# A change to a kernel

A Trainium2 kernel in Tile. Each change is traced through the code before it is run; then its result is given, and at the end why.

## The inputs

From the reference program:

~~~python
D_MODEL = 1024
BATCH = 1
SEQ = 256
DEPTH = 2
N_MIXERS = 4
RMS_EPS = 1e-6
ROPE_THETA = 500000.0
ROPE_FRACTION = 4
A_HEADS = 8
A_HEAD_DIM = D_MODEL // A_HEADS
MOBA_BLOCK = 256
MOBA_TOPK = 3
MOBA_QCHUNK = 16
B_HEADS = 8
B_HEAD_DIM = D_MODEL // (2 * B_HEADS)
B_QBLOCK = 128
SUBLN_EPS = 1e-5
C_WIDTH = D_MODEL
C_BLOCKS = 8
C_BLOCK_DIM = C_WIDTH // C_BLOCKS
C_CONV = 4
LRU_C = 8.0
D_HEADS = 4
D_QK_DIM = D_MODEL // D_HEADS
D_V_DIM = 2 * D_QK_DIM
RET_CHUNK = 128
RET_THETA = 10000.0
GN_EPS = 1e-5
D_FF = 2816
FFN_CONV = 3
kernel_name = "hybrid_moba_diffattn_rglru_retention_trunk"
~~~

The reference program's inputs, by name, type and shape:

~~~text
x: float32 [1, 256, 1024]
norm_mix_g: float32 [2, 1024]
norm_ffn_g: float32 [2, 1024]
norm_final_g: float32 [1024]
a_w_in: float32 [1, 1024, 3072]
a_w_out: float32 [1, 1024, 1024]
b_w_in: float32 [1, 1024, 3072]
b_w_out: float32 [1, 1024, 1024]
b_lam_q1: float32 [1, 64]
b_lam_k1: float32 [1, 64]
b_lam_q2: float32 [1, 64]
b_lam_k2: float32 [1, 64]
b_subln_g: float32 [1, 128]
c_w_in: float32 [0, 1024, 2048]
c_conv_w: float32 [0, 4, 1024]
c_conv_b: float32 [0, 1024]
c_w_a: float32 [0, 8, 128, 128]
c_b_a: float32 [0, 8, 128]
c_w_x: float32 [0, 8, 128, 128]
c_b_x: float32 [0, 8, 128]
c_lambda: float32 [0, 1024]
c_w_out: float32 [0, 1024, 1024]
d_w_in: float32 [0, 1024, 6144]
d_gn_g: float32 [0, 2048]
d_w_out: float32 [0, 2048, 1024]
ffn_w_in: float32 [2, 1024, 5632]
ffn_conv_w: float32 [2, 3, 2816]
ffn_conv_b: float32 [2, 2816]
ffn_w_out: float32 [2, 2816, 1024]
~~~

## The kernel

This version passes the check below.

~~~python
import math
from contextlib import ExitStack, nullcontext
import concourse.bass as bass
import concourse.tile as tile
from concourse import mybir
from concourse._compat import with_exitstack
from concourse.masks import make_identity
F32 = mybir.dt.float32
F32R = mybir.dt.float32r
AF = mybir.ActivationFunctionType
ALU = mybir.AluOpType
PSUM = bass.MemoryType.PSUM
D = 1024
S = 256
NT = S // 128
KT = D // 128
DEPTH = 2
D_FF = 2816
NP = D_FF // 256
RMS_EPS = 1e-6
SUBLN_EPS = 1e-5
LAM_INIT = 0.8 - 0.6 * math.exp(-0.3)
NEG = -1e30
CH = 2048
PER_LAYER = 16 + 3 * NP
ROT = (16, 8)
PRE = 9
CUT = 640
SMALL = 2 * S + 8 * DEPTH * NP + 1 + 256
PLAN = {
    "catch": (1, 6, 16, 0, 11, 16, 2, 3, 19, 20),
    0: {
        "scores": (5.73, 5.535, 6.805, 6.87, 9.75, 9.895, 11.1, 11.4),
        "weigh": (5.735, 7.24, 7.05, 7.115, 10.09, 9.94, 11.69, 12.155),
        "trans_p": (6.2, 7.37, 8.05, 8.12, 11.175, 11.355, 11.97, 12.825),
        "av": (9.54, 8.495, 12.93, 12.97),
        "tables": 44,
    },
    1: {
        "scores": (6.59, 6.92, 7.005, 7.565, 9.72, 10.15, 10.615, 11.02),
        "weigh": (6.59, 7.14, 7.265, 7.895, 9.96, 10.28, 11.63, 12.44),
        "trans_p": (7.465, 8.26, 8.225, 8.645, 10.75, 11.025, 12.255, 12.53),
        "av": (9.66, 8.725, 12.555, 12.525),
        "trans_o": (10.37, 9.68, 13.62, 13.63),
        "tables": 33,
    },
    "pump": (16, 12),
    "norm_mix": (6, 8),
    "norm_ffn": (17, 18),
    "norm_1": (0, 4),
    "norm_2": (21, 23),
    "turn": (10, 16),
}
@with_exitstack
def tile_trunk(
    ctx: ExitStack,
    tc: tile.TileContext,
    x: bass.AP,
    xt: bass.AP,
    wts: bass.AP,
    gains: bass.AP,
    xgain: bass.AP,
    small: bass.AP,
    rope: bass.AP,
    out: bass.AP,
):
    nc = tc.nc
    const = ctx.enter_context(tc.tile_pool(name="const", bufs=1))
    apool = ctx.enter_context(tc.tile_pool(name="apool", bufs=8))
    wpool = ctx.enter_context(tc.tile_pool(name="wpool", bufs=5))
    work = ctx.enter_context(tc.tile_pool(name="work", bufs=2))
    psum = ctx.enter_context(tc.tile_pool(name="psum", bufs=4, space=PSUM))
    def acc():
        return psum.tile([128, 512], F32, name="acc")
    def wk():
        return psum.tile([128, 512], F32, name="wk")
    def arena(shape, dt=F32):
        t = apool.tile([128, 1024], F32, name="arena")
        n = 1
        for s in shape:
            n *= s
        t = t[:, :n]
        if dt != F32:
            t = t.bitcast(dt)
        letters = "abcd"[:len(shape)]
        pat = f"p ({' '.join(letters)}) -> p {' '.join(letters)}"
        return t.rearrange(pat, **{c: s for c, s in zip(letters[:-1], shape[:-1])})
    h = [const.tile([128, D], F32, name=f"h{t}") for t in range(NT)]
    g_tiles = {}
    def load_h():
        for t in range(NT):
            nc.sync.dma_start(h[t], x[t * 128:(t + 1) * 128])
    def load_gain(i):
        g_tiles[i] = work.tile([128, D], F32, name="gain", bufs=1)
        nc.sync.dma_start(g_tiles[i], bass.AP(tensor=gains.tensor, offset=gains.offset + i * D,
                                              ap=[[0, 128], [1, D]]))
    xg = const.tile([128, DEPTH * KT + S], F32, name="xg")
    gT = xg[:, :DEPTH * KT].rearrange("p (l k) -> p l k", l=DEPTH)
    xts = [arena([4, S]) for i in range(2)]
    def x_tile(k):
        return xts[k // 4][:, k % 4] if k else xg[:, DEPTH * KT:]
    def load_xt(engine, k, n):
        engine.dma_start(xts[k // 4][:, k % 4:k % 4 + n], xt[:, k:k + n])
    nc.scalar.dma_start(xg, xgain)
    load_xt(nc.scalar, 1, 1)
    idle = work.tile([128, D], F32, name="junk", bufs=1)[:, :640].bitcast(F32R)
    nc.vector.memset(idle.bitcast(F32), 0.0)
    cm05 = const.tile([128, 4], F32, name="cm05")
    nc.gpsimd.memset(cm05, -0.5)
    warm = const.tile([128, 4], F32, name="warm")
    nc.scalar.activation(warm, cm05, AF.Exp)
    ident = const.tile([128, 128], F32, name="ident")
    make_identity(nc, ident)
    small_t = const.tile([128, SMALL], F32, name="small")
    tab = small_t[:, :2 * S].rearrange("p (i q) -> p i q", i=2)
    conv_t = small_t[:, 2 * S:2 * S + 8 * DEPTH * NP].rearrange("p (l b w) -> p l b w", l=DEPTH, w=4)
    sub_t = small_t[:, SMALL - 257:SMALL - 256]
    lam_t = small_t[:, SMALL - 256:].rearrange("p (i e) -> p i e", i=4)
    raws, WH, WL = {}, {}, {}
    n_chunks = DEPTH * PER_LAYER
    state = {"dma": 0, "split": 0}
    def dma_upto(n):
        while state["dma"] <= min(n, n_chunks - 1):
            c = state["dma"]
            r = wpool.tile([128, CH], F32, name=f"raw{c}", tag="raw", bufs=3)
            if c < 2:
                for i in range(4):
                    k = 4 * c + i
                    if k in (2, 4, 6):
                        load_xt(nc.sync, k, 2)
                    nc.sync.dma_start(r[:, i * 512:(i + 1) * 512], wts[c, :, i * 512:(i + 1) * 512])
            else:
                nc.sync.dma_start(r, wts[c])
            if c == 3:
                load_h()
                nc.sync.dma_start(small_t, small)
            raws[c] = r
            state["dma"] += 1
    behind = {}
    def after(engine):
        return tc.issue_after(behind[engine].ins) if engine in behind else nullcontext()
    pieces = [(c, i * 512, 512) for c in range(2) for i in range(4)]
    pieces += [(c, i * 1024, 1024) for c in range(2, n_chunks) for i in range(2)]
    def split_next():
        c, s, n = pieces[state["split"]]
        if s == 0:
            dma_upto(c)
            WH[c] = wpool.tile([128, CH], F32R, name=f"wh{c}", tag="wh")
            WL[c] = wpool.tile([128, CH], F32R, name=f"wl{c}", tag="wl")
        r = raws[c][:, s:s + n]
        hi, lo = WH[c][:, s:s + n], WL[c][:, s:s + n]
        with after("act"):
            nc.scalar.copy(hi, r)
        with after("dve"):
            nc.vector.tensor_tensor(lo, r, hi.bitcast(F32), op=ALU.subtract)
        state["split"] += 1
        if s + n == CH:
            raws.pop(c)
            dma_upto(c + 3)
    def split_upto(n):
        while state["split"] < min(n + 4, len(pieces)):
            split_next()
    def pump(c):
        return [(PLAN["pump"][0], lambda: split_upto(2 * c + 1)), (PLAN["pump"][1], lambda: split_upto(2 * c + 2))]
    dma_upto(1)
    mask = const.tile([128, 384], F32, name="mask")
    nc.gpsimd.memset(mask, 0.0)
    for s in (0, 256):
        nc.gpsimd.affine_select(out=mask[:, s:s + 128], in_=mask[:, s:s + 128],
                                compare_op=ALU.is_ge, fill=NEG, base=0,
                                pattern=[[-1, 128]], channel_multiplier=1)
    swap = [const.tile([128, 2, S], F32, name=f"swap{i}") for i in range(2)]
    for w in swap:
        nc.gpsimd.memset(w, 0.0)
    swapped = []
    nlam = const.tile([128, 1], F32, name="nlam")
    gs = const.tile([128, 1], F32, name="gs")
    def lam_setup():
        lp = work.tile([128, 64], F32, name="lp", bufs=1)
        ls = work.tile([128, 2], F32, name="ls", bufs=1)
        for i in range(2):
            nc.vector.tensor_tensor(lp, lam_t[:, 2 * i], lam_t[:, 2 * i + 1], op=ALU.mult)
            nc.vector.reduce_sum(ls[:, i:i + 1], lp, axis=mybir.AxisListType.X)
        le = work.tile([128, 2], F32, name="le", bufs=1)
        nc.scalar.activation(le, ls, AF.Exp)
        nc.vector.scalar_tensor_tensor(nlam, le[:, 1:2], -LAM_INIT, le[:, 0:1],
                                       op0=ALU.add, op1=ALU.subtract)
        nc.vector.tensor_scalar(gs, sub_t, 1.0 - LAM_INIT, None, op0=ALU.mult)
    xx = const.tile([128, KT, 2, NT, 128], F32R, name="xx")
    xh = xx[:, :, 0].rearrange("p k t q -> p t k q")
    xl = xx[:, :, 1].rearrange("p k t q -> p t k q")
    st = {}
    def cols(i):
        return slice(i * 512, (i + 1) * 512)
    def start_norm(t):
        st[t] = (work.tile([128, D], F32, name="hn"), work.tile([128, 4], F32, name="st"))
    def stats(t, i):
        junk = work.tile([128, D], F32, name="junk", bufs=1)[:, cols(i)]
        return nc.scalar.activation(junk, h[t][:, cols(i)], AF.Square, scale=1.0 / 32.0,
                             accum_out=st[t][1][:, i:i + 1])
    def rstd(t):
        s = st[t][1]
        r = nc.vector.scalar_tensor_tensor(s[:, 2:3], s[:, 0:1], RMS_EPS, s[:, 1:2],
                                       op0=ALU.add, op1=ALU.add)
        nc.gpsimd.tensor_tensor(s[:, 3:4], s[:, 2:3], cm05[:, 0:1], op=ALU.pow)
        return r
    def normalise(t, gi):
        rstd(t)
        for i in range(2):
            r = nc.vector.scalar_tensor_tensor(st[t][0][:, cols(i)], h[t][:, cols(i)], st[t][1][:, 3:4],
                                           g_tiles[gi][:, cols(i)], op0=ALU.mult, op1=ALU.mult)
        return r
    def hold(t, a, v):
        if t == 1 and state["split"] > 16:
            behind["act"], behind["dve"] = a, v
    def norm_t(t, i):
        p = wk()
        for k in range(4):
            nc.tensor.transpose(p[:, k * 128:(k + 1) * 128],
                                st[t][0][:, (4 * i + k) * 128:(4 * i + k + 1) * 128], ident)
        p = p.rearrange("p (k q) -> p k q", k=4)
        ks = slice(4 * i, 4 * i + 4)
        a = nc.scalar.copy(xh[:, t, ks], p)
        v = nc.vector.tensor_tensor(xl[:, t, ks], p, xh[:, t, ks].bitcast(F32), op=ALU.subtract)
        hold(t, a, v)
    def gain_t(t, i, layer, parts=((0, 1, 2, 3),)):
        for ks in parts:
            p = wk()
            for k in ks:
                nc.tensor.transpose(p[:, k * 128:(k + 1) * 128],
                                    h[t][:, (4 * i + k) * 128:(4 * i + k + 1) * 128], ident)
            for k in ks:
                a = nc.scalar.activation(xh[:, t, 4 * i + k], p[:, k * 128:(k + 1) * 128], AF.Copy,
                                         scale=gT[:, layer, 4 * i + k:4 * i + k + 1])
            for k in ks:
                v = nc.vector.scalar_tensor_tensor(xl[:, t, 4 * i + k], p[:, k * 128:(k + 1) * 128],
                                                   gT[:, layer, 4 * i + k:4 * i + k + 1],
                                                   xh[:, t, 4 * i + k].bitcast(F32),
                                                   op0=ALU.mult, op1=ALU.subtract)
        hold(t, a, v)
    def prep_x(k, engine=None):
        src, g = x_tile(k), gT[:, 0, k:k + 1]
        hi, lo = (xx[:, k, i].rearrange("p t q -> p (t q)") for i in range(2))
        if engine is nc.vector:
            nc.vector.tensor_scalar(hi, src, g, None, op0=ALU.mult)
        else:
            nc.scalar.activation(hi, src, AF.Copy, scale=g)
        nc.vector.scalar_tensor_tensor(lo, src, g, hi.bitcast(F32), op0=ALU.mult, op1=ALU.subtract)
    def mm(o, l, r, start, stop):
        return lambda: nc.tensor.matmul(o, l() if callable(l) else l, r() if callable(r) else r,
                                        start=start, stop=stop)
    def passes(n, lh, ll, rh, rl):
        return ([(k, lh, rh) for k in range(n)] + [(k, lh, rl) for k in range(n)]
                + [(k, ll, rh) for k in range(n)])
    def run(main, smalls=(), unit=1):
        n = len(main)
        at = {}
        for pos, f in smalls:
            at.setdefault(min(pos * unit, n), []).append(f)
        for i in range(n + 1):
            for f in at.get(i, []):
                f()
            if i < n:
                main[i]()
    def proj(o, c0, t):
        r = []
        for c in (c0, c0 + 1):
            for k in (0, 2):
                r += proj_part(o, c, 4 * (c - c0), k, t, c == c0 and k == 0, c > c0 and k == 2)
        return r
    def proj_part(o, c, kt, k0, t, first, last):
        r = []
        for ph in range(3):
            for k in (k0, k0 + 1):
                l = (xh, xh, xl)[ph][:, t, kt + k]
                w = (WH, WL, WH)[ph]
                r.append(mm(o, l, lambda w=w, k=k: w[c][:, k * 512:(k + 1) * 512], first and ph == 0 and k == k0,
                            last and ph == 2 and k == k0 + 1))
        return r
    def mixer(layer, base):
        hd = 128 if layer == 0 else 64
        half = ROT[layer]
        scale = hd ** -0.5
        fill = {}
        tr = {}
        vs = {}
        pt = {}
        oT = {}
        def load_tab():
            nc.sync.dma_start(tab, rope[layer])
        if layer:
            load_tab()
        def tables():
            p = wk()
            for t in range(NT):
                nc.tensor.transpose(p[:, t * 128:(t + 1) * 128],
                                    st[t][1][:, 3:4].to_broadcast([128, 128]), ident)
            for i in range(2):
                nc.vector.tensor_tensor(tab[:, i], p[:, :S], tab[:, i], op=ALU.mult)
        def evac_qk(p, kind, hf, j):
            if j == 0:
                tr[kind, hf] = arena([4, S])
            q = tr[kind, hf][:, 2 * j:2 * j + 2]
            pv = p.rearrange("p (n q) -> p n q", n=2)
            w = swap[len(swapped) % 2]
            swapped.append(w)
            for o in range(0, 128, hd):
                for a, b in ((o, o + 32), (o + 32, o)):
                    nc.scalar.copy(w[a:a + half], pv[b:b + half])
            n = 128 - hd + 32 + half
            nc.vector.tensor_tensor(q, pv, tab[:, 0, None].to_broadcast([128, 2, S]), op=ALU.mult)
            nc.vector.tensor_tensor(w[:n], w[:n], tab[:n, 1, None].to_broadcast([n, 2, S]), op=ALU.mult)
            nc.vector.tensor_tensor(q[:n], q[:n], w[:n], op=ALU.add)
        def evac_v(p, hf, t):
            if t == 0:
                vs[hf] = arena([NT, 512])
            nc.scalar.activation(vs[hf][:, t], p, AF.Copy, scale=st[t][1][:, 3:4])
        maps = 1 if layer == 0 else 2
        probs = {}
        def scores(hh):
            hf, hl = divmod(hh, 4)
            q, k = tr["q", hf], tr["k", hf]
            es = []
            sm = work.tile([128, 4, 2 * maps], F32, name="smx", bufs=3)
            for m in range(maps):
                r = slice(m * hd, (m + 1) * hd) if maps == 2 else slice(0, 128)
                p = wk()
                for b, (tq, tk) in enumerate(((0, 0), (1, 0), (1, 1))):
                    nc.tensor.matmul(p[:, b * 128:(b + 1) * 128], q[r, hl, tq * 128:(tq + 1) * 128],
                                     k[r, hl, tk * 128:(tk + 1) * 128], start=True, stop=True)
                s = work.tile([128, 384], F32, name="sc", bufs=4)
                for tq in range(2):
                    c = slice(0, 128) if tq == 0 else slice(128, 384)
                    i = 2 * m + tq
                    nc.vector.tensor_tensor_reduce(s[:, c], p[:, c], mask[:, c], 1.0, NEG,
                                                   op0=ALU.add, op1=ALU.max,
                                                   accum_out=sm[:, 0, i:i + 1])
                es.append(s)
            nc.vector.tensor_scalar(sm[:, 1], sm[:, 0], -scale, None, op0=ALU.mult)
            for m in range(maps):
                for tq in range(2):
                    c = slice(0, 128) if tq == 0 else slice(128, 384)
                    i = 2 * m + tq
                    nc.scalar.activation(es[m][:, c], es[m][:, c], AF.Exp, bias=sm[:, 1, i:i + 1],
                                         scale=scale, accum_out=sm[:, 2, i:i + 1])
            probs[hh] = (es, sm)
        def weigh(hh):
            es, sm = probs[hh]
            nc.vector.reciprocal(sm[:, 3], sm[:, 2])
            if maps == 2:
                nc.vector.tensor_scalar(sm[:, 3, 2:4], sm[:, 3, 2:4], nlam, None, op0=ALU.mult)
            for tq in range(2):
                c = slice(0, 128) if tq == 0 else slice(128, 384)
                if maps == 1:
                    nc.vector.tensor_scalar(es[0][:, c], es[0][:, c], sm[:, 3, tq:tq + 1], None,
                                            op0=ALU.mult)
                else:
                    nc.vector.tensor_scalar(es[1][:, c], es[1][:, c], sm[:, 3, 2 + tq:3 + tq], None,
                                            op0=ALU.mult)
                    nc.vector.scalar_tensor_tensor(es[0][:, c], es[0][:, c], sm[:, 3, tq:tq + 1],
                                                   es[1][:, c], op0=ALU.mult, op1=ALU.add)
        def trans_p(hh):
            es, _ = probs.pop(hh)
            if hh % 2 == 0:
                pt[hh // 2] = arena([2, 384])
            p = wk()
            for b in range(3):
                nc.tensor.transpose(p[:, b * 128:(b + 1) * 128], es[0][:, b * 128:(b + 1) * 128], ident)
            nc.scalar.copy(pt[hh // 2][:, hh % 2], p[:, :384])
        def oT_of(hf):
            if hf not in oT:
                oT[hf] = (arena([NT, 4, 128], F32R), arena([NT, 4, 128], F32R))
            return oT[hf]
        def av_a(pair):
            hf = pair // 2
            v = vs[hf]
            p = wk()
            for j in range(2):
                hl = (2 * pair + j) % 4
                P = pt[pair][:, j]
                vv = [v[:, t, hl * 128:(hl + 1) * 128] for t in range(2)]
                o = p[:, j * 256:(j + 1) * 256]
                nc.tensor.matmul(o[:, 0:128], vv[0], P[:, 0:128], start=True, stop=True)
                nc.tensor.matmul(o[:, 128:256], vv[0], P[:, 128:256], start=True, stop=False)
                nc.tensor.matmul(o[:, 128:256], vv[1], P[:, 256:384], start=False, stop=True)
            oh, ol = oT_of(hf)
            k = (2 * pair) % 4
            pv = p.rearrange("p (j t q) -> p t j q", j=2, t=2)
            nc.scalar.copy(oh[:, :, k:k + 2], pv)
            nc.vector.tensor_tensor(ol[:, :, k:k + 2], pv, oh[:, :, k:k + 2].bitcast(F32),
                                    op=ALU.subtract)
        on = {}
        def av_b(hf, t):
            v = vs[hf]
            p = wk()
            for hl in range(4):
                P = pt[2 * hf + hl // 2][:, hl % 2]
                vv = [v[:, i, hl * 128:(hl + 1) * 128] for i in range(2)]
                o = p[:, hl * 128:(hl + 1) * 128]
                if t == 0:
                    nc.tensor.matmul(o, P[:, 0:128], vv[0], start=True, stop=True)
                else:
                    nc.tensor.matmul(o, P[:, 128:256], vv[0], start=True, stop=False)
                    nc.tensor.matmul(o, P[:, 256:384], vv[1], start=False, stop=True)
            o = work.tile([128, 4, 128], F32, name="qsb", bufs=3)
            s = work.tile([128, 3, 4], F32, name="sub")
            nc.scalar.activation(o.rearrange("p n e -> p (n e)"), p, AF.Square, scale=128 ** -0.5)
            nc.vector.reduce_sum(s[:, 0], o, axis=mybir.AxisListType.X)
            nc.vector.tensor_scalar(s[:, 1], s[:, 0], SUBLN_EPS, None, op0=ALU.add)
            nc.gpsimd.tensor_tensor(s[:, 2], s[:, 1], cm05, op=ALU.pow)
            nc.vector.tensor_tensor(o, p.rearrange("p (n e) -> p n e", n=4),
                                    s[:, 2, :, None].to_broadcast([128, 4, 128]), op=ALU.mult)
            on[hf, t] = o
        def trans_o(hf, t):
            o = on.pop((hf, t))
            oh, ol = oT_of(hf)
            p = wk()
            for k in range(4):
                nc.tensor.transpose(p[:, k * 128:(k + 1) * 128], o[:, k], ident)
            pv = p.rearrange("p (k q) -> p k q", k=4)
            nc.scalar.activation(oh[:, t], pv, AF.Copy, scale=gs)
            nc.vector.scalar_tensor_tensor(ol[:, t], pv, gs, oh[:, t].bitcast(F32),
                                           op0=ALU.mult, op1=ALU.subtract)
        def ev(time, f, *a):
            sl = int(time)
            fill.setdefault(sl, []).append((int((time - sl) * 24 + 0.01), lambda: f(*a)))
        plan = PLAN[layer]
        for f, name in ((scores, "scores"), (weigh, "weigh"), (trans_p, "trans_p")):
            for hh in range(8):
                ev(plan[name][hh], f, hh)
        if layer == 0:
            for i in range(4):
                ev(plan["av"][i], av_a, i)
        else:
            for i in range(4):
                ev(plan["av"][i], av_b, i // 2, i % 2)
                ev(plan["trans_o"][i], trans_o, i // 2, i % 2)
        def form_b(o, c0, hl):
            r = []
            for c in (c0, c0 + 1):
                for ph in range(3):
                    for k in range(4):
                        w = (WH, WL, WH)[ph]
                        r.append(mm(o, lambda w=w, c=c, k=k: w[c][:, k * 512 + hl * 128:
                                                                 k * 512 + (hl + 1) * 128],
                                    (xh, xh, xl)[ph][:, :, 4 * (c - c0) + k],
                                    c == c0 and ph == 0 and k == 0, c > c0 and ph == 2 and k == 3))
            return r
        def later(f, *a):
            fill.setdefault(slot + 1, []).insert(0, (0, lambda: f(*a)))
        slot = 0
        for i, (kind, hf) in enumerate((("v", 0), ("q", 0), ("k", 0), ("q", 1), ("k", 1), ("v", 1))):
            if layer == 0 and i == 0:
                ps = [acc(), acc()]
                for k in range(KT):
                    if k == 0:
                        prep_x(0, nc.vector)
                    elif k == 1:
                        prep_x(1)
                    elif k % 2 == 0:
                        prep_x(k)
                        prep_x(k + 1)
                    split_next()
                    for ph in range(3):
                        for t in range(2):
                            c = k // 4
                            f = (k % 4) * 512
                            nc.tensor.matmul(ps[t], (xh, xl, xh)[ph][:, t, k],
                                             (WH, WH, WL)[ph][c][:, f:f + 512],
                                             start=k == 0 and ph == 0, stop=k == KT - 1 and ph == 2)
                split_upto(6)
                for t in range(2):
                    stats(t, 0)
                    stats(t, 1)
                for t in range(2):
                    rstd(t)
                fixed.__exit__(None, None, None)
                slot = 1
                for t in (1, 0):
                    later(evac_v, ps[t], 0, t)
                slot = 2
                continue
            for t in range(2):
                sm = fill.get(slot, [])
                if slot == 0:
                    sm = [(PLAN["norm_1"][i], lambda i=i: gain_t(1, i, layer)) for i in range(2)]
                if slot == 2 - layer:
                    sm.append((plan["tables"], tables))
                if slot == 4 and layer == 0:
                    load_gain(0)
                if slot == 2 or slot != 3:
                    p = acc()
                if slot == 2:
                    p1 = acc()
                if layer == 0 and slot < 6:
                    f = PLAN["catch"]
                    for at, n in {2: ((0, 8),), 3: ((f[1], 9), (f[2], 10)),
                                  4: ((f[3], 12), (f[4], 13), (f[5], 14)),
                                  5: ((f[6], 15), (f[7], 16), (f[8], 17), (f[9], 18))}[slot]:
                        sm.append((at, lambda n=n: split_upto(n)))
                else:
                    sm = pump(base + 2 * i + 3 + t) + sm
                if kind == "v":
                    run(proj(p, base + 2 * i, t), sm)
                    if slot == 0:
                        load_gain(layer)
                        lam_setup()
                    later(evac_v, p, hf, t)
                else:
                    f = [form_b(p[:, :S], base + 2 * i, 2 * t), form_b(p[:, S:], base + 2 * i, 2 * t + 1)]
                    if slot == 2:
                        f = [form_b(p[:, :S], base + 2, 0), form_b(p1[:, :S], base + 2, 2)]
                        f = [f[0][:12], f[1][:12], f[0][12:], f[1][12:]]
                    if slot == 3:
                        f = [form_b(p[:, S:], base + 2, 1), form_b(p1[:, S:], base + 2, 3)]
                        later(evac_qk, p1, kind, hf, 1)
                        later(evac_qk, p, kind, hf, 0)
                    run([m for g in f for m in g], sm, unit=2)
                    if slot > 3:
                        later(evac_qk, p, kind, hf, t)
                slot += 1
        b = base + 12
        po = {}
        def part(hf, t, n, lo):
            oh, ol = oT[lo]
            c = b + 2 * lo + n
            r = []
            for ph in range(3):
                for k in range(4):
                    r.append(mm(po[t, n], (oh, oh, ol)[ph][:, t, k],
                                (WH, WL, WH)[ph][c][:, k * 512:(k + 1) * 512],
                                lo == 0 and ph == 0 and k == 0, lo == 1 and ph == 2 and k == 3))
            return r
        for n in range(2):
            for t in range(2):
                po[t, n] = acc()
            run(part(0, 0, n, 0) + part(0, 1, n, 0), fill.get(slot, []) + pump(b + n + 4))
            slot += 1
        split_upto(2 * (b + 6) + 2)
        tail(lambda t: part(1, t, 0, 1), lambda t: part(1, t, 1, 1), po, layer)
    def tail(m0, m1, po, gi=None):
        mix = gi is None
        def add_h(t, n):
            if n == 0:
                start_norm(t)
            c = cols(n)
            nc.vector.tensor_tensor(h[t][:, c], po[t, n], h[t][:, c], op=ALU.add)
            behind["act"] = stats(t, n)
            if n == 1:
                if mix:
                    behind["dve"] = rstd(t)
                else:
                    behind["dve"] = normalise(t, gi)
        run(m0(0) + m1(0), [(12, lambda: add_h(0, 0))])
        add_h(0, 1)
        sm = [(12, lambda: add_h(1, 0))]
        for i, at in enumerate(PLAN["norm_mix" if mix else "norm_ffn"]):
            sm.append((at, lambda i=i: gain_t(0, i, 1) if mix else norm_t(0, i)))
        run(m0(1) + m1(1), sm)
        add_h(1, 1)
    def finish(outp, po, gi):
        def products(t, n, *where):
            return outp(NP - 2, t, n, *where) + outp(NP - 1, t, n, *where)
        g = g_tiles[gi]
        s = [work.tile([128, 8], F32, name=f"fin{t}", bufs=1) for t in range(NT)]
        hg = [work.tile([128, D], F32, name="hn") for t in range(NT)]
        def add(t, c, p):
            nc.vector.tensor_tensor(h[t][:, c], p, h[t][:, c], op=ALU.add)
        def piece(t, c, i):
            junk = work.tile([128, D], F32, name="junk", bufs=1)[:, c]
            nc.scalar.activation(junk, h[t][:, c], AF.Square, scale=1.0 / 32.0,
                                 accum_out=s[t][:, i:i + 1])
            nc.vector.tensor_tensor(hg[t][:, c], h[t][:, c], g[:, c], op=ALU.mult)
            if i == 1:
                nc.vector.scalar_tensor_tensor(s[t][:, 3:4], s[t][:, 0:1], RMS_EPS, s[t][:, 1:2],
                                               op0=ALU.add, op1=ALU.add)
            if i == 2:
                nc.vector.tensor_tensor(s[t][:, 4:5], s[t][:, 3:4], s[t][:, 2:3], op=ALU.add)
        def scaled(t, v):
            nc.gpsimd.tensor_tensor(s[t][:, 5:6], v, cm05[:, 0:1], op=ALU.pow)
            r = s[t][:, 5:6]
            a, b = slice(0, CUT), slice(CUT, D)
            nc.vector.tensor_scalar(hg[t][:, a], hg[t][:, a], r, None, op0=ALU.mult)
            nc.sync.dma_start(out[t * 128:(t + 1) * 128, a], hg[t][:, a])
            nc.scalar.activation(hg[t][:, b], hg[t][:, b], AF.Copy, scale=r)
            nc.scalar.dma_start(out[t * 128:(t + 1) * 128, b], hg[t][:, b])
        c = [slice(0, 512), slice(512, 1024), slice(512, 768), slice(768, 1024)]
        run(products(0, 0) + products(0, 1), [(12, lambda: add(0, c[0], po[0, 0])),
                                              (12, lambda: piece(0, c[0], 0))])
        add(0, c[1], po[0, 1])
        piece(0, c[1], 1)
        scaled(0, s[0][:, 3:4])
        add(1, c[1], po[1, 1])
        q = [wk()[:, :256] for i in range(2)]
        run(products(1, 0) + products(1, 1, q[0], 0) + products(1, 1, q[1], 256),
            [(12, lambda: add(1, c[0], po[1, 0])), (12, lambda: piece(1, c[0], 0)),
             (24, lambda: add(1, c[2], q[0])), (24, lambda: piece(1, c[2], 1))])
        add(1, c[3], q[1])
        piece(1, c[3], 2)
        scaled(1, s[1][:, 4:5])
    def ffn(layer, base):
        def chunk(j, what):
            return base + 3 * j + (0, 1, 2)[what]
        G = {}
        def first_pair(t):
            p = acc()
            r = []
            for c in range(2):
                for ph in range(3):
                    for k in range(4):
                        r.append(mm(p, (xh, xh, xl)[ph][:, t, 4 * c + k],
                                    (WH, WL, WH)[ph][chunk_of[0, c]][:, k * 512:(k + 1) * 512],
                                    c == 0 and ph == 0 and k == 0, c == 1 and ph == 2 and k == 3))
            return p, r
        def form_b(j, u, blocks=(0, 1)):
            c = chunk_of[j, u]
            hi, lo = (w[c].rearrange("p (k b f) -> p k b f", k=KT, b=2) for w in (WH, WL))
            ps = [(b, wk()) for b in blocks]
            r = [mm(p, hi[:, k, b], xx[:, k].rearrange("p c t q -> p (c t q)"), k == 0, False)
                 for b, p in ps for k in range(KT)]
            r += [mm(p[:, 256:], lo[:, k, b], xx[:, k, 0].rearrange("p t q -> p (t q)"), False, k == KT - 1)
                  for b, p in ps for k in range(KT)]
            return ps, r
        def summed(name, b, p):
            if b == 0:
                parts[name] = work.tile([128, 2, 256], F32, name=name)
            z = parts[name][:, b]
            nc.scalar.copy(z, p[:, :256])
            nc.vector.tensor_tensor(z, z, p[:, 256:], op=ALU.add)
            return z
        parts = {}
        def gated(j, b, z):
            if b == 0:
                G[j] = work.tile([128, 2, 256], F32, name="qsb", bufs=3)
            y = G[j]
            cw = conv_t[:, layer, 2 * j + b]
            nc.vector.tensor_scalar(y[:, b], z, cw[:, 2:3], cw[:, 3:4], op0=ALU.mult, op1=ALU.add)
            for s in (1, 2):
                nc.vector.scalar_tensor_tensor(y[:, b, s:], z[:, :256 - s], cw[:, 2 - s:3 - s],
                                               y[:, b, s:], op0=ALU.mult, op1=ALU.add)
            if b == 1:
                nc.scalar.activation(y, y, AF.Silu)
        def parts_done(j, u, ps):
            for b, p in ps:
                z = summed(("zg", "zu")[u], b, p)
                if u == 0:
                    gated(j, b, z)
                elif b == 1:
                    post_up(j, parts["zu"])
        def post_gate(j, p):
            y = work.tile([128, 2, 256], F32, name="qsb", bufs=3)
            for b in range(2):
                cw = conv_t[:, layer, 2 * j + b]
                pb = p[:, b * 256:(b + 1) * 256]
                nc.scalar.activation(y[:, b], pb, AF.Identity, bias=cw[:, 3:4], scale=cw[:, 2:3])
                for s in (1, 2):
                    nc.vector.scalar_tensor_tensor(y[:, b, s:], pb[:, :256 - s], cw[:, 2 - s:3 - s],
                                                   y[:, b, s:], op0=ALU.mult, op1=ALU.add)
            nc.scalar.activation(y, y, AF.Silu)
            G[j] = y
        def post_up(j, p):
            y = G[j]
            nc.vector.tensor_tensor(y, y, p, op=ALU.mult)
            g = arena([2, 2, 256], F32R)
            nc.scalar.copy(g[:, 0], y)
            nc.vector.tensor_tensor(g[:, 1], y, g[:, 0].bitcast(F32), op=ALU.subtract)
            G[j] = g
        po = {}
        def outp(j, t, n, o=None, off=0):
            g = G[j]
            c = chunk_of[j, 2]
            w = 512 if o is None else 256
            first = j == (NP - 2 if o is not None else 0)
            last = j == (NP - 3 if (layer, t, n) == (DEPTH - 1, 1, 1) and o is None else NP - 1)
            r = []
            for ph in range(3):
                for k in range(2):
                    at = k * 1024 + n * 512 + off
                    r.append(mm(po[t, n] if o is None else o, g[:, (0, 0, 1)[ph], k, t * 128:(t + 1) * 128],
                                (WH, WL, WH)[ph][c][:, at:at + w],
                                first and ph == 0 and k == 0, last and ph == 2 and k == 1))
            return r
        seq = ffn_order()
        chunk_of = {key: base + i for i, key in enumerate(seq)}
        tok = {}
        tok[0], r = first_pair(0)
        run(r, [(PLAN["norm_2"][i], lambda i=i: norm_t(1, i)) for i in range(2)])
        split_upto(2 * (base + 4) + 2)
        if layer == DEPTH - 1:
            load_gain(DEPTH)
        pg = wk()
        pu = wk()
        def turn(t):
            for u, p in enumerate((pg, pu)):
                for b in range(2):
                    nc.tensor.transpose(p[:, b * 256 + t * 128:b * 256 + (t + 1) * 128],
                                        ts[t][:, u * 256 + b * 128:u * 256 + (b + 1) * 128], ident)
        ts = {}
        def evac_tok(t):
            ts[t] = work.tile([128, 512], F32, name="qsb", bufs=3)
            nc.scalar.copy(ts[t], tok[t])
        evac_tok(0)
        tok[1], r = first_pair(1)
        run(r, [(PLAN["turn"][0], lambda: turn(0))])
        evac_tok(1)
        split_upto(2 * (base + 5) + 2)
        def both():
            turn(1)
            post_gate(0, pg)
            post_up(0, pu.rearrange("p (b q) -> p b q", b=2))
        for u in range(2):
            for b in range(2):
                ps, r = form_b(1, u, (b,))
                run(r, [(PLAN["turn"][1], both)] if u == 0 and b == 0 else ())
                parts_done(1, u, ps)
            if u == 0:
                split_upto(2 * (base + 6) + 2)
        for t in range(2):
            for n in range(2):
                po[t, n] = acc()
        for j in range(2, NP):
            for u in range(2):
                split_upto(2 * (chunk_of[j, u] + 3) + 2)
                for blocks in ((0,), (1,)) if (j, u) == (NP - 1, 1) else ((0, 1),):
                    ps, r = form_b(j, u, blocks)
                    run(r)
                    parts_done(j, u, ps)
                if u == 0:
                    split_upto(2 * (chunk_of[j, u] + 4) + 2)
                    r = []
                    for t in range(2):
                        for n in range(2):
                            r += outp(j - 2, t, n)
                    run(r)
        split_upto(2 * (base + len(seq) + 2) + 2)
        if layer == DEPTH - 1:
            finish(outp, po, DEPTH)
        else:
            tail(lambda t: outp(NP - 2, t, 0) + outp(NP - 1, t, 0),
                 lambda t: outp(NP - 2, t, 1) + outp(NP - 1, t, 1), po)
    fixed = tc.manual_schedule()
    fixed.__enter__()
    w = wk()
    for i in range(PRE):
        nc.tensor.matmul(w, idle[:, :128], idle[:, 128:], start=True, stop=True)
    for t in range(2):
        start_norm(t)
    for layer in range(DEPTH):
        base = layer * PER_LAYER
        mixer(layer, base)
        ffn(layer, base + 16)
def ffn_order():
    seq = [(0, 0), (0, 1), (1, 0), (1, 1)]
    for j in range(2, NP):
        seq += [(j, 0), (j - 2, 2), (j, 1)]
    seq += [(NP - 2, 2), (NP - 1, 2)]
    return seq
def kernel(**inputs):
    import numpy as np
    import concourse.bacc as _bacc
    import concourse.tile as _tile
    from concourse.bass_utils import run_bass_kernel_spmd as _run
    a = {n: np.ascontiguousarray(np.asarray(v)) for n, v in inputs.items()}
    f = np.float32
    chunks = []
    def rows(w):
        return w.reshape(-1, 128, w.shape[1]).transpose(1, 0, 2)
    for layer, m in enumerate("ab"):
        half = ROT[layer]
        perm = np.concatenate([np.arange(half), np.arange(2 * half, 32 + half),
                               np.arange(half, 2 * half), np.arange(32 + half, 8 * half)])
        perm = (np.arange(0, 512, 8 * half)[:, None] + perm).reshape(-1)
        w = a[f"{m}_w_in"][0]
        for part, hf in ((2, 0), (0, 0), (1, 0), (0, 1), (1, 1), (2, 1)):
            c = w[:, part * D + hf * 512:part * D + (hf + 1) * 512]
            c = rows(c if part == 2 else c[:, perm])
            chunks += [c[:, 0:4], c[:, 4:8]]
        w = a[f"{m}_w_out"][0]
        for k in range(2):
            for n in range(2):
                chunks.append(rows(w[k * 512:(k + 1) * 512, n * 512:(n + 1) * 512]))
        wi, wo = a["ffn_w_in"][layer], a["ffn_w_out"][layer]
        for j, u in ffn_order():
            s = slice(j * 256, (j + 1) * 256)
            if j == 0 and u < 2:
                both = np.concatenate([wi[u * 512:(u + 1) * 512, :256],
                                       wi[u * 512:(u + 1) * 512, D_FF:D_FF + 256]], axis=1)
                chunks.append(rows(both))
            elif u == 2:
                chunks.append(rows(wo[s]))
            else:
                chunks.append(rows(wi[:, u * D_FF:(u + 1) * D_FF][:, s]))
    wts = np.stack([c.reshape(128, CH) for c in chunks])
    gains = np.stack([a["norm_ffn_g"][0], a["norm_ffn_g"][1], a["norm_final_g"]])
    conv = np.concatenate([a["ffn_conv_w"], a["ffn_conv_b"][:, None]], axis=1)
    conv = np.ascontiguousarray(conv.reshape(DEPTH, 4, 2 * NP, 128).transpose(3, 0, 2, 1))
    lams = np.stack([a[f"b_lam_{n}"][0] for n in ("q1", "k1", "q2", "k2")])
    subln = a["b_subln_g"][0][:, None]
    rope = np.zeros((DEPTH, 128, 2, S), f)
    rope[:, :, 0] = 1
    for layer, half in enumerate(ROT):
        inv = f(500000.0) ** (-np.arange(0, 2 * half, 2, dtype=f) / f(2 * half))
        ang = np.arange(S, dtype=f)[:, None] * inv.astype(f)[None, :]
        cos = np.cos(ang.astype(np.float64)).astype(f).T
        sin = np.sin(ang.astype(np.float64)).astype(f).T
        for o in range(0, 128, 8 * half):
            for at, s in ((o, -sin), (o + 32, sin)):
                rope[layer, at:at + half, 0] = cos
                rope[layer, at:at + half, 1] = s
    small = np.concatenate([rope[0].reshape(128, -1), conv.reshape(128, -1), subln,
                            np.broadcast_to(lams.reshape(1, -1), (128, 256))], axis=1)
    xt = a["x"][0].T.reshape(KT, 128, S).transpose(1, 0, 2)
    gainsT = a["norm_mix_g"].reshape(DEPTH * KT, 128).T
    xgain = np.concatenate([gainsT, xt[:, 0]], axis=1)
    arrays = {"x": a["x"][0], "xt": xt, "wts": wts, "gains": gains, "xgain": xgain, "small": small,
              "rope": rope}
    nc = _bacc.Bacc("TRN2", target_bir_lowering=False, num_devices=1)
    feed, args = {}, []
    for name, v in arrays.items():
        v = np.ascontiguousarray(v)
        feed[f"in_{name}_dram"] = v
        args.append(nc.dram_tensor(f"in_{name}_dram", v.shape, mybir.dt.from_np(v.dtype),
                                   kind="ExternalInput").ap())
    args.append(nc.dram_tensor("out_0_dram", (S, D), F32, kind="ExternalOutput").ap())
    with _tile.TileContext(nc) as tc:
        tile_trunk(tc, *args)
    r = _run(nc, [feed], core_ids=[0])
    return np.asarray(r.results[0]["out_0_dram"]).reshape(1, S, D)
~~~

## The check

Each version is built for the chip and then run in the instruction-level simulator with its race detector on. The run must end, and the outputs must be finite and agree with the reference within bounds. A version can fail by a data race, a semaphore race, a deadlock, NaN or inf, wrong values, a read of memory that it has not written, or a refusal by the build. The simulator fills memory that was never written with NaN and refuses most reads of bytes that still belong to an earlier tile. Tile gives a tile its slot at its first write; tiles of one tag take their slots in the order in which the code first writes them, while other ready work may be reordered; a deadlock over slots is found when the kernel is built.

## Change 1, to the kernel above

~~~diff
--- before.py
+++ after.py
@@ -24,7 +24,7 @@
 CH = 2048
 PER_LAYER = 16 + 3 * NP
 ROT = (16, 8)
-PRE = 9
+PRE = 8
 CUT = 640
 SMALL = 2 * S + 8 * DEPTH * NP + 1 + 256
 PLAN = {
@@ -574,30 +574,47 @@
             if i == 1:
                 nc.vector.scalar_tensor_tensor(s[t][:, 3:4], s[t][:, 0:1], RMS_EPS, s[t][:, 1:2],
                                                op0=ALU.add, op1=ALU.add)
-            if i == 2:
-                nc.vector.tensor_tensor(s[t][:, 4:5], s[t][:, 3:4], s[t][:, 2:3], op=ALU.add)
-        def scaled(t, v):
+        def power(t, v):
             nc.gpsimd.tensor_tensor(s[t][:, 5:6], v, cm05[:, 0:1], op=ALU.pow)
-            r = s[t][:, 5:6]
-            a, b = slice(0, CUT), slice(CUT, D)
-            nc.vector.tensor_scalar(hg[t][:, a], hg[t][:, a], r, None, op0=ALU.mult)
-            nc.sync.dma_start(out[t * 128:(t + 1) * 128, a], hg[t][:, a])
-            nc.scalar.activation(hg[t][:, b], hg[t][:, b], AF.Copy, scale=r)
-            nc.scalar.dma_start(out[t * 128:(t + 1) * 128, b], hg[t][:, b])
+            return s[t][:, 5:6]
+        def store(engine, t, c):
+            engine.dma_start(out[t * 128:(t + 1) * 128, c], hg[t][:, c])
         c = [slice(0, 512), slice(512, 1024), slice(512, 768), slice(768, 1024)]
         run(products(0, 0) + products(0, 1), [(12, lambda: add(0, c[0], po[0, 0])),
                                               (12, lambda: piece(0, c[0], 0))])
         add(0, c[1], po[0, 1])
         piece(0, c[1], 1)
-        scaled(0, s[0][:, 3:4])
+        r = power(0, s[0][:, 3:4])
+        for e in (slice(0, CUT), slice(CUT, D)):
+            if e.start == 0:
+                nc.vector.tensor_scalar(hg[0][:, e], hg[0][:, e], r, None, op0=ALU.mult)
+            else:
+                nc.scalar.activation(hg[0][:, e], hg[0][:, e], AF.Copy, scale=r)
+            store(nc.sync, 0, e)
         add(1, c[1], po[1, 1])
+        def before_last():
+            add(1, c[2], q[0])
+            piece(1, c[2], 1)
+            junk = work.tile([128, D], F32, name="junk", bufs=1)[:, c[3]]
+            nc.scalar.activation(junk, h[1][:, c[3]], AF.Square, scale=1.0 / 32.0, accum_out=s[1][:, 6:7])
+            nc.vector.tensor_tensor(s[1][:, 4:5], s[1][:, 3:4], s[1][:, 6:7], op=ALU.add)
         q = [wk()[:, :256] for i in range(2)]
         run(products(1, 0) + products(1, 1, q[0], 0) + products(1, 1, q[1], 256),
-            [(12, lambda: add(1, c[0], po[1, 0])), (12, lambda: piece(1, c[0], 0)),
-             (24, lambda: add(1, c[2], q[0])), (24, lambda: piece(1, c[2], 1))])
+            [(12, lambda: add(1, c[0], po[1, 0])), (12, lambda: piece(1, c[0], 0)), (24, before_last)])
+        junk = [work.tile([128, D], F32, name=n, bufs=1)[:, :256] for n in ("junk", "gain")]
+        nc.scalar.activation(junk[0], q[1], AF.Square, scale=1.0 / 32.0, accum_out=s[1][:, 2:3])
+        nc.vector.tensor_tensor_reduce(junk[1], q[1], h[1][:, c[3]], 2.0 / 1024.0, s[1][:, 4:5],
+                                       op0=ALU.mult, op1=ALU.add, accum_out=s[1][:, 7:8])
+        nc.vector.tensor_tensor(s[1][:, 4:5], s[1][:, 7:8], s[1][:, 2:3], op=ALU.add)
         add(1, c[3], q[1])
-        piece(1, c[3], 2)
-        scaled(1, s[1][:, 4:5])
+        r = power(1, s[1][:, 4:5])
+        e = [slice(0, 448), slice(448, 768), c[3]]
+        nc.scalar.activation(hg[1][:, e[0]], hg[1][:, e[0]], AF.Copy, scale=r)
+        nc.vector.tensor_scalar(hg[1][:, e[1]], hg[1][:, e[1]], r, None, op0=ALU.mult)
+        store(nc.sync, 1, e[1])
+        store(nc.scalar, 1, e[0])
+        nc.vector.scalar_tensor_tensor(hg[1][:, e[2]], h[1][:, e[2]], r, g[:, e[2]], op0=ALU.mult, op1=ALU.mult)
+        store(nc.sync, 1, e[2])
     def ffn(layer, base):
         def chunk(j, what):
             return base + 3 * j + (0, 1, 2)[what]
~~~

### Trace

1. The hunks in order.
 - `PRE = 9` becomes `PRE = 8`: one warm-up matmul fewer into the first `wk` tile.
 - In `finish`, the `i == 2` branch of `piece` goes, and `scaled` is split into `power` (GpSimd pow into `s[t][:, 5:6]`) and `store` (a DMA of `hg[t][:, c]`).
 - Row tile 0 is scaled in a two-trip loop, with both stores on sync.
 - `before_last` replaces the two entries at position 24. It adds a square of `h[1][:, c[3]]` into column 6 and a sum into column 4.
 - After the last `run`, `junk` becomes two new tiles of pool `work`, tags "junk" and "gain", both `bufs=1`. An ACT square of `q[1]` goes to column 2, and a `tensor_tensor_reduce` of `q[1]` and `h[1][:, c[3]]` goes to column 7.
 - Row tile 1 is written in three parts: 0:448, 448:768 and 768:1024. The last is formed from `h`, `r` and `g`.

2. `PRE`. The loop `for i in range(PRE)` writes `w` with `start=True, stop=True` each time, and nothing reads `w`. With 8 trips the tile is still written and released, and no count elsewhere uses `PRE`. Closed.

3. Row tile 0. First trip: `e = slice(0, 640)`, vector scaling, then a store on sync. Second trip: `e = slice(640, 1024)`, ACT scaling, then a store on sync. `piece(0, c[0], 0)` and `piece(0, c[1], 1)` wrote `hg[0]` columns 0:512 and 512:1024. The value passed to `power` is column 3, written in the `i == 1` branch from columns 0 and 1. The output ranges 0:640 and 640:1024 cover the row. Closed on coverage and on writers.

4. Does `before_last` read anything unwritten? `q` is assigned after the function is defined but before `run` calls it. For t = 1, n = 1 the main list holds 12 matmuls of `products(1, 0)`, 12 into `q[0]` and 12 into `q[1]`. Position 24 therefore comes after `q[0]` is complete, and `add(1, c[2], q[0])` reads finished sums. `piece(1, c[2], 1)` writes columns 1 and 3, reading column 0 from position 12. The new square reads `h[1][:, 768:1024]`, which `add(1, c[1], po[1, 1])` updated earlier. Column 6 is within the `[128, 8]` tile and is written before the sum `4 = 3 + 6`. Closed.

5. Is the arithmetic right? Let p be `q[1]` and h the value already in `h[1][:, c[3]]`. The needed sum is of (p + h)²/1024 = p²/1024 + 2ph/1024 + h²/1024. Column 6 holds the third term, since (1/32)² = 1/1024. Column 2 holds the first. The reduce multiplies the products by 2/1024 and starts from column 4, giving the second term plus what column 4 holds. Then `s4 = s7 + s2`. The reduce reads the old `h`, because `add(1, c[3], q[1])` is traced after it, and Tile keeps that write behind the read. The statistic is right.

6. Operand legality of the reduce. `q[1]` is in PSUM and `h[1]` in SBUF, so there is one PSUM tensor input; the Trainium skill's page "PSUM — Partial Sum Buffer" allows a VectorE instruction at most one. The start value `s[1][:, 4:5]` is a `[128, 1]` fp32 operand. The passing code gives this argument as the number `NEG`; whether the builder takes an access pattern there is not visible in the printed lines. No fault follows from what is shown.

7. The "junk" tile. Earlier junk tiles are written only by squares whose output nobody reads, the last of them in `before_last`. Each releases its slot once that ACT square ends. The new `junk[0]` follows, and nothing before its release needs it. This slot turns over freely.

8. The "gain" tile: who holds that slot? `load_gain` makes `g_tiles[i] = work.tile([128, D], F32, name="gain", bufs=1)` in the same pool. With no explicit tag, both share one tag with one slot. In layer 1, `load_gain(DEPTH)` runs in `ffn`, and `finish(outp, po, DEPTH)` binds `g = g_tiles[gi]` to that tile. So `g` occupies the only "gain" slot when `finish` begins.

9. When can `g` leave the slot? A release depends on every accessor of the tile. The accessors of `g` are the DMA, the products in `piece`, and at the end `nc.vector.scalar_tensor_tensor(hg[1][:, e[2]], h[1][:, e[2]], r, g[:, e[2]], ...)`. That last read is traced after the reduce that first writes `junk[1]`, the new "gain" tile.

10. Can the last read of `g` run before the reduce? Follow its `r`: `r = power(1, s[1][:, 4:5])` reads column 4, written by `tensor_tensor(s[1][:, 4:5], s[1][:, 7:8], s[1][:, 2:3])`. That reads column 7, which is the reduce's `accum_out`. The same read also needs `h[1][:, 768:1024]` after `add(1, c[3], q[1])`, which must follow the reduce's read of the old `h`. So the final product needs the reduce by two routes.

11. The ring: the reduce writes `junk[1]` and needs the "gain" slot; the slot needs the release of `g`; the release needs the final product; the final product needs `r` and the new `h`; both need the reduce. No reordering breaks it, since every link is a data dependency or a slot wait. There is no second slot, as both calls say `bufs=1`. `fixed.__exit__` was called in layer 0, and in any case the ring does not depend on the chosen order.

12. Could this instead appear as a read of bytes owned by another tile? That would need `g` to be released before its last traced access. The release depends on all accessors, so the new tile waits instead of overwriting. The overlap does not come about; the wait does.

13. The remaining stores. `e` gives 0:448, 448:768 and 768:1024, which cover the row. `piece` wrote `hg[1]` columns 0:768, and the final product writes 768:1024 before its store. No fault here.

14. Weighing. The slot ring over "gain" is certain on every schedule and is met while the kernel is being built, before any simulated instruction. The unshown legality of a pointer as the reduce's start value is the only rival, and it is only possible. The forecast is a deadlock over the single "gain" slot, reported by the build.

Verdict before the run: it deadlocks (chance of passing: 3 in 100).

### Result

The version deadlocked.

~~~text
DeadlockException: Deadlock detected!
Tile gain_5525 (needed by I-5527, InstCustomDveAnt from kernel.py::606) is waiting for a slot of tag 'gain' (without tag= or offset=, a tile's tag is its name) of pool 'work' (bufs=1); all of that tag's slots are held by gain_4040.
If the tiles on a line above must be live at the same time, raise bufs= for their tag or give some of them another tag.
  line 842, in kernel: with _tile.TileContext(nc) as tc:
~~~

## Trying a fix

Steps 8 to 11 found this fault: gain_4040 is `g`, gain_5525 is `junk[1]`, and I-5527 is the reduce. The repair needs scratch outside tag 'gain'; `hg[1][:, c[3]]` is live, still unwritten, and later overwritten whole, so it costs no slot.

~~~diff
--- before.py
+++ after.py
@@ -602,5 +602,5 @@
         run(products(1, 0) + products(1, 1, q[0], 0) + products(1, 1, q[1], 256),
             [(12, lambda: add(1, c[0], po[1, 0])), (12, lambda: piece(1, c[0], 0)), (24, before_last)])
-        junk = [work.tile([128, D], F32, name=n, bufs=1)[:, :256] for n in ("junk", "gain")]
+        junk = [work.tile([128, D], F32, name="junk", bufs=1)[:, :256], hg[1][:, c[3]]]
         nc.scalar.activation(junk[0], q[1], AF.Square, scale=1.0 / 32.0, accum_out=s[1][:, 2:3])
         nc.vector.tensor_tensor_reduce(junk[1], q[1], h[1][:, c[3]], 2.0 / 1024.0, s[1][:, 4:5],
~~~

The reduce no longer asks for a 'gain' slot, so `g` may live until the final product. That product rewrites columns 768:1024 of `hg[1]` without reading them, and the store follows it; the earlier stores use other columns. The new write-after-write lies on one tracked tile. What remains is the pointer start value of the reduce, which the deadlock kept from being simulated; a pass is likely. Chance of passing: 88 in 100.

The patched version passed the check.

The run confirms that the slot ring is gone and that every part of the change stands together, the access pattern as the reduce's start value included; no hunk was tested alone, and the patched version was not run on a chip. The patch cures the fault. It adds no wait that matters: the closing product already needed the reduce through `r`. By the code, a separate tile of a tag whose slots are free by then, such as "qsb", should also do.

## Why change 1 failed

The rule comes from the message and the code: in pool `work` a tile's tag is its name, and with `bufs=1` a new tile of that tag waits for the last access to the old one, so that access must not depend on the new tile's first write. Before the change only `load_gain` asked for "gain", and no read of an earlier gain depended on the next load.

On a chip. The build stops while the instructions are being ordered, so no program exists and nothing reaches a chip.

The trace in hindsight. Steps 8 to 11 decided it: one tag, one slot, and a last read of `g` that depends on the reduce. The message confirms the slot wait and its tag; the rest of the ring is read from the code.

Step 7 is false: "Earlier junk tiles are written only by squares whose output nobody reads". `idle` is also a "junk" tile; a memset writes it and the warm-up matmuls read it. The slot is still free by `finish`, so the finding stands.

Step 6 left open whether the reduce's start value may be an access pattern. The patched version keeps `s[1][:, 4:5]` there, so the build and the simulator accept it. The squares and cross term that step 5 worked out ran in it too, and the outputs agreed with the reference within bounds.

To carry over. When a change borrows an existing tag for scratch, find the tile whose slot the new tile must take; with `bufs=1` on the tag it is the one before it. List every access of that tile, reads and writes alike, and check whether any of them depends on the instruction that first writes the new tile.
